# A change to a kernel

A Trainium2 kernel in raw Bass. Each change is traced through the code before it is run; then its result is given, and at the end why.

## The inputs

From the reference program:

~~~python
D_MODEL = 1024
BATCH = 1
SEQ = 2048
DEPTH = 1
D_MIX = D_MODEL
D_ATTN = D_MIX // 2
D_POOL = D_MIX - D_ATTN
HEAD_DIM = 64
N_Q_HEADS = D_ATTN // HEAD_DIM
N_KV_HEADS = 2
Q_PER_KV = N_Q_HEADS // N_KV_HEADS
D_KV = N_KV_HEADS * HEAD_DIM
WINDOW = 128
BLOCK = 128
N_BUCKETS = 32
MAX_DISTANCE = 128
POOL_WINDOWS = (2, 4, 8, 16)
N_POOL_GROUPS = len(POOL_WINDOWS)
POOL_GROUP = D_POOL // N_POOL_GROUPS
D_IN = 2 * D_ATTN + 2 * D_KV + 2 * D_POOL
EPS = 1e-6
NEG = -1e30
D_A = D_MODEL
D_B = D_MODEL
D_MIX_2 = D_A + D_B
N_GROUPS_A = 8
N_HEADS_B = 8
HEAD_DIM_B = D_B // N_HEADS_B
CHUNK = 128
SHORT_CONV = 3
FILTER_EMB = 33
FILTER_HIDDEN = 64
DECAY_TARGET = 1e-2
FAST_DECAY_PCT = 0.3
SLOW_DECAY_PCT = 1.5
D_IN_2 = 4 * D_A + 3 * D_B
_drawn_inputs = setup_inputs
def setup_inputs(seed=0):
    out = dict(first_inputs(seed))
    for name, value in second_inputs(seed + 1).items():
        if name != "x":
            out[name + "_2"] = value
    return out
def setup_inputs(seed=0):
    import zlib
    import numpy as np
    out = dict(_drawn_inputs(seed))
    spreads = {}
    factors = {'attn_sink': 8.0,
     'conv_b_2': 200.0,
     'filt_w1_2': 179.26,
     'filt_b1_2': 200.0,
     'filt_freq1_2': 200.0,
     'filt_w2_2': 168.854,
     'filt_b2_2': 200.0,
     'filt_freq2_2': 200.0,
     'filt_w3_2': 164.152,
     'filt_b3_2': 200.0,
     'filt_freq3_2': 200.0,
     'filt_w_out_2': 157.571,
     'sgu_norm_w_2': 11.095,
     'sgu_norm_b_2': 27.904,
     'sgu_b_2': 5.165,
     'conv_w_2': 2.972,
     'hyena_skip_2': 3.103}
    for name, (base, spread) in spreads.items():
        noise = np.random.default_rng([zlib.crc32(name.encode()), seed]).standard_normal(out[name].shape)
        drawn = base * np.exp(spread * noise) if base else spread * noise
        out[name] = __import__('jax').numpy.asarray(drawn.astype(out[name].dtype))
    for name, factor in factors.items():
        out[name] = (out[name] * factor).astype(out[name].dtype)
    return out
~~~

## The kernel

This version passes the check below. Parts that the changes do not touch are left out, as marked.

~~~python
import math
from contextlib import ExitStack
import concourse.bass as bass
import numpy as np
from concourse import mybir
F32 = mybir.dt.float32
F32R = mybir.dt.float32r
ALU = mybir.AluOpType
ACT = mybir.ActivationFunctionType
AX_X = mybir.AxisListType.X
P = 128
D = 1024
S = 2048
KD = D // P
# ... lines 15 to 45 left out
def filter_row(eng, dst, src, rows, r, loaded):
    k, n = (0, 0) if r == 0 else ((r + 2) // 3, (r + 2) % 3)
    for half in range(2):
        row = bass.AP(src.tensor, (n * rows + k) * S + 1024 * half, [[0, HID], [1, 1024]])
        eng.dma_start(dst[HID * half:HID * half + HID], row).then_inc(loaded, 16)
# ... lines 51 to 104 left out
def first_block(nc, ctx, A, M, WOH, WOL, FH, FL, PS, kept, x1_d, h1_d, h2_d, wv_d):
# ... lines 106 to 253 left out
    def first_sync(sp, ahead_of_last, behind_mix, behind_stores):
        xt = A["x"].rearrange("o (i p) d -> p (o i) d", p=P)
        def tokens(c):
            chunk = slice(X_CHUNKS[c], X_CHUNKS[c + 1])
# ... lines 258 to 275 left out
        for half in range(2):
            p = slice(HID * half, HID * half + HID)
            sp.dma_start(W1[p, 0], A["filt_w1_2"]).then_inc(const_in, 16)
            sp.dma_start(VEC[p], A["filt_vec"]).then_inc(const_in, 16)
        for j, (kind, g, e0) in enumerate(tiles1):
            if j == 0:
                continue
            if 5 <= j < 9:
                h = slice((j - 5) * REL_HEADS, (j - 4) * REL_HEADS)
# ... lines 285 to 340 left out
        for half in range(2):
            p = slice(HID * half, HID * half + HID)
# ... lines 343 to 366 left out
    def first_scalar(s, ahead_of_scale, ahead_of_square, behind_square):
# ... lines 368 to 429 left out
        def features_high(i):
            s.wait_ge(attn_done, 2 * i + 2)
            s.wait_ge(pt_in[i % 2], 16 * (i // 2 + 1))
            if i >= 2:
                s.wait_ge(mix_done, i - 1)
            s.activation(FH[:, i % 2, 0:4], GA[:, :, P * i:P * i + P], ACT.Copy).then_inc(fh_done, 1)
            s.activation(FH[:, i % 2, 4:8], FL[:, i % 2, 4:8].bitcast(F32), ACT.Copy).then_inc(fh_done, 1)
# ... lines 437 to 444 left out
        for st, (n, g) in enumerate(STEPS):
# ... lines 446 to 457 left out
            if st == len(STEPS) - 2:
                s.wait_ge(wo_in, 16 * KD)
                s.wait_ge(scores_done, len(STEPS))
                features_high(0)
                weights_high(0)
        weights_high(1)
        features_high(1)
        for k in range(2, KD):
            weights_high(k)
        for i in range(NT):
# ... lines 468 to 474 left out
            if i + 2 < NT:
                features_high(i + 2)
# ... lines 477 to 495 left out
    def first_vector(v, ahead_of_last):
# ... lines 497 to 613 left out
        def features_low(i):
            v.wait_ge(fh_done, 2 * i + 2)
            v.tensor_tensor(FL[:, i % 2, 0:4], GA[:, :, P * i:P * i + P], FH[:, i % 2, 0:4].bitcast(F32), ALU.subtract)
            v.tensor_tensor(FL[:, i % 2, 4:8], FL[:, i % 2, 4:8].bitcast(F32), FH[:, i % 2, 4:8].bitcast(F32),
                            ALU.subtract).then_inc(fl_done, 1)
        gate(len(STEPS) - 2)
        features_low(0)
# ... lines 621 to 623 left out
        features_low(1)
# ... lines 625 to 630 left out
        for i in range(NT):
# ... lines 632 to 645 left out
            if i + 2 < NT:
                features_low(i + 2)
# ... lines 648 to 834 left out
CH = 256
NCH = D // CH
CC_WORDS = 2 * CH + 32
class Kept:
    def __init__(self, ctx, nc):
# ... lines 840 to 846 left out
        self.ya_stored = [sem("ya_stored%d" % i) for i in range(2)]
        self.y_in = [sem("y_in%d" % i) for i in range(2)]
# ... lines 849 to 852 left out
        self.yh_done = sem("yh_done")
        self.yl_done = sem("yl_done")
EARLY_OPS = 39
def first_layer(v, link, x, vec, bufs, first, last):
# ... lines 857 to 875 left out
    def pair_sum(s_, e, n, part, t, tmp):
        stt(s_, n, -part, t, MUL, ADD)
# ... lines 878 to 880 left out
        stt(tmp, n, -part, tmp, MUL, SUB)
# ... lines 882 to 984 left out
def second_inputs(nc, A, PS, first, first_ctx, CC, HP, kept, h1_d, h2_d, vn_d, bi_d, u_d, gx_d, yb_d, wv_d):
    with ExitStack() as outer:
# ... lines 987 to 1011 left out
        WR = region(6144, 2, 1024)
# ... lines 1013 to 1033 left out
        def row_load(eng, r):
            if r >= 4:
                eng.wait_ge(row_used, r - 3)
            filter_row(eng, ROWS[r % 4], h1_d, HID, r, row_in[r % 4])
# ... lines 1038 to 1063 left out
        def weight_load(eng, w):
            e0 = tiles[weights[w]][2]
            eng.dma_start(WR[:, w % 2].rearrange("p (k e) -> p k e", e=P), wv2[:, :, e0:e0 + P]).then_inc(wr_in[w % 2], 16)
        with ExitStack() as ctx:
# ... lines 1068 to 1087 left out
            def values_sync(sp):
# ... lines 1089 to 1106 left out
                def filter_constants():
                    for half in range(2):
                        p = slice(HID * half, HID * half + HID)
# ... lines 1110 to 1172 left out
            def values_scalar(s_, ahead_of_last):
# ... lines 1174 to 1183 left out
                def features_high(i):
                    s_.wait_ge(hh_in[i % 4], 16 * (i // 4 + 1))
                    if i == 4:
                        s_.wait_ge(first.h1_done, 1)
                    elif i == 8:
                        s_.wait_ge(first.h1_stored, 32)
                        s_.wait_ge(first.hs_transposed, NT)
                    elif i == 12:
                        s_.wait_ge(first.ht_stored, 16 * NT)
                    s_.activation(HX[:, high_at(i)], raw(i), ACT.Copy).then_inc(high_done, 1)
                def ahead_of_scale():
                    values_high(0)
                    features_high(0)
                    features_high(1)
                def ahead_of_square():
                    values_high(1)
                def behind_square():
                    values_high(2)
                    features_high(2)
                    values_high(3)
                    features_high(3)
                first.scalar(s_, ahead_of_scale, ahead_of_square, behind_square)
                features_high(4)
                for s in range(STEPS):
                    if s + 5 < NT:
                        features_high(s + 5)
# ... lines 1210 to 1220 left out
            def values_vector(v, ahead_of_last):
# ... lines 1222 to 1231 left out
                def features_low(i):
                    v.wait_ge(high_done, i + 1)
                    v.tensor_tensor(HX[:, low_at(i)], raw(i), HX[:, high_at(i)].bitcast(F32), ALU.subtract).then_inc(low_done, 1)
                def first_split():
                    values_low(0)
                    features_low(0)
                    features_low(1)
                    values_low(1)
                    values_low(2)
                    features_low(2)
                    values_low(3)
                    features_low(3)
                first.vector(v, first_split)
                for s in range(STEPS):
# ... lines 1246 to 1270 left out
                    if s + 4 < NT:
                        features_low(s + 4)
# ... lines 1273 to 1348 left out
        with ExitStack() as ctx:
# ... lines 1350 to 1383 left out
            def low_ready(eng, w):
                if w < 2:
                    eng.wait_ge(wl_done, NV + w + 1)
                else:
                    eng.wait_ge(low_added, 16 * (w - 1))
# ... lines 1389 to 1392 left out
            def _(sp):
# ... lines 1394 to 1407 left out
                for j, (kind, n, _) in enumerate(tiles):
                    if kind == "u":
                        sp.wait_ge(sgu_done, n + 1)
                        sp.dma_start(yb_d[n], AB[n % 2]).then_inc(yb_stored[n % 2], 16)
# ... lines 1412 to 1449 left out
            def _(s):
# ... lines 1451 to 1460 left out
                for j, (kind, n, _) in enumerate(tiles):
# ... lines 1462 to 1483 left out
                    elif (kind, n) == LAST_TILE:
                        w = CW[:, 8 * CONV.index(kind) + n]
                        s.wait_ge(gx_stored, 16 * (n + 1))
                        for half in range(2):
                            s.wait_ge(last_half_done, half + 1)
                            part = slice(1024 * half, 1024 * half + 1024)
                            s.activation(AB[0][:, part], ps[:, part], ACT.Identity, bias=w[:, 3:4], scale=w[:, 1:2]).then_inc(last_evac, 1)
# ... lines 1491 to 1592 left out
            def _(t):
# ... lines 1594 to 1604 left out
                for j, (kind, n, _) in enumerate(tiles):
# ... lines 1606 to 1615 left out
                    elif kind == "third":
                        t.wait_ge(h2_done, 1)
                        for side in range(2):
                            for c in range(NTC):
                                p = slice(HID * (c // 2), HID * (c // 2) + HID)
# ... lines 1621 to 1646 left out
def reduce_angle(link, v, x, out, tmp):
    link(v.tensor_scalar(tmp, x, float(np.float32(0.5 / math.pi)), MAGIC, ALU.mult, ALU.add))
    link(v.tensor_scalar(tmp, tmp, MAGIC, None, ALU.subtract))
    for i, part in enumerate(TWO_PI):
        dst = out if i == len(TWO_PI) - 1 else x
        link(v.scalar_tensor_tensor(out=dst, in0=tmp, scalar=-part, in1=x, op0=ALU.mult, op1=ALU.add))
# ... lines 1653 to 1657 left out
def long_convolution(nc, A, CC, HP, KX, M, PS, kept, L, gx_d, u_d, ya_d, yb_d):
    with ExitStack() as ctx:
# ... lines 1660 to 1687 left out
        LAST = 2 * NCH - 1
        GX_LAST = region_of(HP, 0, 2, S // 2)
        YR, WR, GP = late_regions(KX)
# ... lines 1691 to 1706 left out
        def lag_of(cc):
            return 2 if cc == NCH - 1 else 1
# ... lines 1709 to 1750 left out
        ya_stored = kept.ya_stored
        block = ctx.enter_context(nc.Block())
        @block.sync
        def _(sp):
            def chunk_constants(cc):
                c0 = CH * cc
                if cc >= 2:
                    sp.wait_ge(k_weighted, 16 * (cc - 1))
                for d in range(2):
                    sp.dma_start(WOC[cc % 2][HID * d:HID * d + HID],
                                 A["filt_w_out_2"][:, D * d + c0:D * d + c0 + CH]).then_inc(chunk_in[cc % 2], 16)
            def channels_in(ug):
                if ug:
                    sp.wait_ge(utr_done, 4 * ug)
                sp.dma_start(UIN, u_d[ug]).then_inc(uin_in, 16)
            def gate_in(ug):
                if ug == LAST:
                    sp.wait_ge(utr_done, 4 * LAST + 4)
                elif ug:
                    sp.wait_ge(ya_stored[(ug - 1) % 2], 16 * ((ug + 1) // 2))
                sp.dma_start(gated(ug), u_d[ug]).then_inc(gu_last_in if ug == LAST else gu_in, 16)
            def gate_half(n):
                ug, half = n // 2, n % 2
                if ug == LAST:
                    sp.wait_ge(kgen_done, 16 * NCH)
                elif n >= 2:
                    sp.wait_ge(gx_used, n - 1)
                sp.dma_start(gate_part(n), gx_d[ug][:, 1024 * half:1024 * half + 1024]).then_inc(gx_last_in if ug == LAST else gx_in[half], 16)
            def gated_out(ug):
                sp.wait_ge(ya_done, ug + 1)
                sp.dma_start(ya_d[ug], gated(ug)).then_inc(ya_stored[ug % 2], 16)
            sp.wait_ge(kept.u_stored, 128)
            channels_in(0)
            for dst, name in ((AF, "c_fwd"), (AFU.rearrange("p a b -> p (a b)"), "c_fwd_u"), (AI, "c_inv"),
                              (SKIP, "hyena_skip_2"), (IDENT, "c_ident")):
                sp.dma_start(dst, A[name]).then_inc(const2_in, 16)
            sp.dma_start(M[:, 0:8192], A["c_fft"]).then_inc(fc_in, 16)
            chunk_constants(1)
            channels_in(1)
            sp.wait_ge(kept.gx_stored, 128)
            for cc in range(NCH):
                gate_in(2 * cc)
                gate_half(4 * cc)
                gate_half(4 * cc + 1)
                if cc + 1 < NCH:
                    if cc + 2 < NCH:
                        chunk_constants(cc + 2)
                    channels_in(2 * cc + 2)
                    channels_in(2 * cc + 3)
                    gate_half(4 * cc + 2)
                    gated_out(2 * cc)
                    gate_in(2 * cc + 1)
                    gate_half(4 * cc + 3)
                    gated_out(2 * cc + 1)
            gate_in(LAST)
            gate_half(2 * LAST)
            gate_half(2 * LAST + 1)
# ... lines 1808 to 1819 stand in the diff
            gated_out(LAST - 1)
            gated_out(LAST)
            for n in range(7, 9):
                sp.wait_ge(kept.wl_done, n - W_SLOTS + 1)
                late_weights(sp, A, WR, n, kept.wo_in)
            sp.wait_ge(ya_stored[0], 16 * NCH)
        @block.gpsimd
        def _(g):
            def absolute_added(kq):
                if kq < 16 or kq % 16 == 0:
                    return
                g.wait_ge(kabs_done, kq + 1)
                if sums_before(kq):
                    g.wait_ge(kabs_summed, 16 * sums_before(kq))
                g.dma_start(KSUM, KABS[kq % 2], accum_op=ALU.add).then_inc(kabs_summed, 16)
            for kq in range(16, 16 * NCH):
                g.wait_ge(k_weighted, kq - 3)
                g.dma_start(DEC[kq % 4], A["c_decay"][kq - 16]).then_inc(decay_in[kq % 4], 16)
                absolute_added(kq - 4)
            for kq in range(16 * NCH - 4, 16 * NCH):
                absolute_added(kq)
        @block.scalar
        def _(s):
            def decays(kq):
                if kq == 0:
                    s.wait_ge(kept.first_in, 64)
                if kq >= 4:
                    s.wait_ge(k_weighted, kq - 3)
                for x in range(2):
                    s.activation(DEC[kq % 4][:, CH * x:CH * x + CH], DELTA, ACT.Exp,
                                 scale=TNEG[:, 2 * kq + x:2 * kq + x + 1]).then_inc(decay_done, 1)
            def absolute(kq):
                cc, j = kq // 16, kq % 16
                s.wait_ge(k_weighted, kq + 1)
                out = KB[cc % 2][:, 512 * j:512 * j + 512]
                if j == 0:
                    if cc:
                        s.wait_ge(l1_done, cc)
                    s.activation(KSUM, out, ACT.Abs).then_inc(kabs_done, 1)
                else:
                    if cc == 0 and j > 2:
                        s.wait_ge(kabs_added, j - 2)
                    elif cc and j <= 2:
                        s.wait_ge(kabs_added, 15)
                        if cc > 1:
                            s.wait_ge(kabs_summed, 16 * 15 * (cc - 1))
                    elif cc:
                        s.wait_ge(kabs_summed, 16 * (sums_before(kq) - 1))
                    s.activation(KABS[j % 2], out, ACT.Abs).then_inc(kabs_done, 1)
            def inputs_out(ug):
                for q in range(4):
                    n = 4 * ug + q
                    s.wait_ge(utr_done, n + 1)
                    if q == 0 and ug:
                        s.wait_ge(au_done, 8 * ug)
                    s.activation(UIP[:, 2 * q:2 * q + 2], PS[:, q % 2, :].rearrange("p (a y c) -> p a y c", a=2, y=2),
                                 ACT.Copy).then_inc(ui_done, 1)
            def skip(ug):
                if ug == LAST:
                    s.wait_ge(gu_last_in, 16)
                else:
                    s.wait_ge(gu_in, 16 * (ug + 1))
                s.activation(gated(ug), gated(ug), ACT.Copy, scale=SKIP[:, ug:ug + 1]).then_inc(skipped, 1)
            def inverse_out(n):
                s.wait_ge(inv_done, n + 1)
                s.activation(UTB[:, n % 16], PS[:, 6, :].rearrange("p (y c) -> p y c", y=2), ACT.Copy).then_inc(z_done, 1)
            decays(0)
            for kq in range(16):
                if kq < 15:
                    decays(kq + 1)
                absolute(kq)
            s.wait_ge(const2_in, 16 * 5)
            inputs_out(0)
            inputs_out(1)
            for cc in range(NCH):
                for p in range(16):
                    n = 16 * cc + p
                    bank, ks = banks_of(n)[0], KS[:, p % 3]
                    s.wait_ge(kf_done, n + 1)
                    if n >= 3:
                        s.wait_ge(pm_done, n - 2)
                    for to in range(2):
                        s.activation(ks[HID * to:HID * to + HID, 0], PS[0:HID, bank, :], ACT.Copy).then_inc(ks_done, 1)
                    for to in range(2):
                        s.activation(ks[HID * to:HID * to + HID, 1], PS[HID:P, bank, :], ACT.Copy,
                                     scale=1.0 - 2.0 * to).then_inc(ks_done, 1)
                    if p == 0:
                        s.wait_ge(ks_done, ks_count(n) - 1)
                        s.activation(ks[0:1, 1, 0:CH], PS[HID:HID + 1, bank, 0:CH], ACT.Copy, scale=-1.0).then_inc(ks_done, 1)
                    if p >= lag_of(cc):
                        inverse_out(n - lag_of(cc))
                    if p:
                        if cc + 1 < NCH:
                            absolute(n + 15)
                        elif p in (12, 13):
                            s.wait_ge(au_done, 64)
                            features_high(s, kept, L, p - 12, 1)
                if cc + 1 == NCH:
                    s.wait_ge(uf_done, 64)
                    inverse_out(16 * cc + 14)
                    weights_high(s, kept, L, 0)
                    weights_high(s, kept, L, 1)
                    inverse_out(16 * cc + 15)
                    s.wait_ge(pm_done, 64)
                    weights_high(s, kept, L, 2)
                    skip(2 * cc)
                    weights_high(s, kept, L, 3)
                    skip(2 * cc + 1)
                    for n in range(4, W_EARLY):
                        weights_high(s, kept, L, n)
                    continue
                absolute(16 * cc + 31)
                for n in range(16 * cc + 16 - lag_of(cc), 16 * cc + 16):
                    inverse_out(n)
                skip(2 * cc)
                inputs_out(2 * cc + 2)
                inputs_out(2 * cc + 3)
                skip(2 * cc + 1)
        @block.vector
        def _(v):
            v.memset(ONES, 1.0).then_inc(ones_set, 1)
            def weighted(kq):
                cc, j = kq // 16, kq % 16
                v.wait_ge(kgen_done, kq + 1)
                if cc:
                    v.wait_ge(decay_in[kq % 4], 16 * ((kq - 16) // 4 + 1))
                else:
                    v.wait_ge(decay_done, 2 * kq + 2)
                if j == 0 and cc >= 2:
                    v.wait_ge(ia_done, 8 * (cc - 1))
                out = KB[cc % 2][:, 512 * j:512 * j + 512]
                v.tensor_tensor(out.rearrange("p (c x) -> p x c", x=2), PS[:, sample_bank(kq), :].rearrange("p (x c) -> p x c", x=2),
                                DEC[kq % 4].rearrange("p (x c) -> p x c", x=2), ALU.mult).then_inc(k_weighted, 1)
            def summed(kq):
                j = kq
                if j:
                    v.wait_ge(kabs_done, kq + 1)
                    if j > 1:
                        v.wait_ge(kabs_added, j - 1)
                    v.tensor_tensor(KSUM, KSUM, KABS[j % 2], ALU.add).then_inc(kabs_added, 1)
            def filter_turned(cc, groups):
                for g in groups:
                    n = 16 * cc + g
                    if g == 0:
                        v.wait_ge(kabs_done, 16 * cc + 16)
                    v.wait_ge(ak_done, n + 1)
                    v.transpose(KTC[cc % 2][:, 16 * g:16 * g + 16], PS[:, n % 4, :]).then_inc(kt_done, 1)
            def inputs_turned(ug):
                ct = ug % 2
                for g in range(4):
                    n = 4 * ug + g
                    v.wait_ge(au_done, 2 * n + 2)
                    if g == 0 and ct == 0 and ug:
                        v.wait_ge(it_done, 2 * ug)
                    v.transpose(UTC[:, P * ct + 32 * g:P * ct + 32 * g + 32],
                                PS[:, 2 * (g % 2):2 * (g % 2) + 2, :].rearrange("p x (c i) -> p c x i", i=16)).then_inc(ut_done, 1)
            def outputs_turned(ug, halves=(0, 1)):
                cc, ct = ug // 2, ug % 2
                v.wait_ge(z_done, 16 * cc + 16)
                for h in halves:
                    c = P * ct + 64 * h
                    v.transpose(KTC[cc % 2][:, c:c + 64], UTC[:, c:c + 64]).then_inc(it_done, 1)
            def norm(cc):
                v.wait_ge(l1_done, cc + 1)
                for ct in range(2):
                    v.tensor_scalar(RL[:, cc % 2, ct:ct + 1], PS[:, 6 + ct, 0:1], 1e-6, None, ALU.add).then_inc(l1_read, 1)
                v.wait_ge(l1_read, 2 * cc + 2)
                v.reciprocal(RL[:, cc % 2], RL[:, cc % 2]).then_inc(rl_done, 1)
            def gate(ug):
                cc = ug // 2
                v.wait_ge(rl_done, cc + 1)
                v.wait_ge(skipped, ug + 1)
                gu = gated(ug).rearrange("p (m i) -> p i m", i=32)
                for q in range(4):
                    v.wait_ge(ia_done, 4 * ug + q + 1)
                    v.scalar_tensor_tensor(out=gu[:, 8 * q:8 * q + 8], in0=PS[:, 4 + q, :].rearrange("p (i m) -> p i m", m=64),
                                           scalar=RL[:, cc % 2, ug % 2:ug % 2 + 1], in1=gu[:, 8 * q:8 * q + 8],
                                           op0=ALU.mult, op1=ALU.add).then_inc(yc_done, 1)
            def gate_product(ug):
                v.wait_ge(yc_done, 4 * ug + 4)
                for half in range(2):
                    if ug == LAST:
                        v.wait_ge(gx_last_in, 32)
                    else:
                        v.wait_ge(gx_in[half], 16 * (ug + 1))
                    part = gated(ug)[:, 1024 * half:1024 * half + 1024]
                    ins = v.tensor_tensor(part, part, gate_part(2 * ug + half), ALU.mult).then_inc(gx_used, 1)
                v.wait_ge(gx_used, 2 * ug + 2)
                v.sem_inc(ya_done, 1)
            for kq in range(16):
                weighted(kq)
                if kq > 1:
                    summed(kq - 2)
            filter_turned(0, range(0, 1))
            summed(14)
            filter_turned(0, range(1, 2))
            summed(15)
            filter_turned(0, range(2, 16))
            norm(0)
            inputs_turned(0)
            inputs_turned(1)
            for cc in range(NCH):
                for p in range(16):
                    n = 16 * cc + p
                    u, ks = PS[:, banks_of(n)[1], :], KS[:, p % 3]
                    v.wait_ge(uf_done, n + 1)
                    v.wait_ge(ks_done, ks_count(n))
                    if n:
                        v.wait_ge(y_done, n)
                    v.tensor_tensor(PM[:, 0], u, ks[:, 0], ALU.mult)
                    v.tensor_tensor(PM[0:HID, 1], u[HID:P], ks[0:HID, 1], ALU.mult)
                    v.tensor_tensor(PM[HID:P, 1], u[0:HID], ks[HID:P, 1], ALU.mult).then_inc(pm_done, 1)
                    v.wait_ge(pm_done, n + 1)
                    v.tensor_tensor(UTB[:, p], PM[:, 0].rearrange("p (y c) -> p y c", y=2),
                                    PM[:, 1].rearrange("p (y c) -> p y c", y=2), ALU.subtract).then_inc(y_done, 1)
                    if cc + 1 < NCH:
                        weighted(n + 16)
                    elif p in (13, 14):
                        features_low(v, kept, L, p - 13, 1)
                if cc + 1 == NCH:
                    weights_low(v, kept, L, 0)
                    weights_low(v, kept, L, 1)
                    outputs_turned(2 * cc)
                    weights_low(v, kept, L, 2)
                    outputs_turned(2 * cc + 1)
                    weights_low(v, kept, L, 3)
                    gate(2 * cc)
                    gate_product(2 * cc)
                    gate(2 * cc + 1)
                    gate_product(2 * cc + 1)
                    for n in range(4, W_EARLY):
                        weights_low(v, kept, L, n)
                    continue
                if cc + 1 < NCH:
                    filter_turned(cc + 1, range(0, 6))
                    outputs_turned(2 * cc, (0,))
                    filter_turned(cc + 1, range(6, 11))
                    outputs_turned(2 * cc, (1,))
                    filter_turned(cc + 1, range(11, 16))
                    norm(cc + 1)
                outputs_turned(2 * cc + 1)
                gate(2 * cc)
                if cc + 1 < NCH:
                    inputs_turned(2 * cc + 2)
                gate_product(2 * cc)
                if cc + 1 < NCH:
                    inputs_turned(2 * cc + 3)
                gate(2 * cc + 1)
                gate_product(2 * cc + 1)
        @block.tensor
        def _(t):
            h3 = H3.rearrange("p (m i) -> p i m", i=32)
            u16 = UIN.rearrange("p (k i) -> p i k", i=16)
            def generate(kq):
                cc, j = kq // 16, kq % 16
                if j == 0:
                    if cc:
                        t.wait_ge(chunk_in[cc % 2], 32 * ((cc + 1) // 2))
                    else:
                        t.wait_ge(kept.first_in, 64)
                if kq >= 16:
                    t.wait_ge(k_weighted, kq)
                elif kq >= 2:
                    t.wait_ge(k_weighted, kq - 1)
                if j == 0 and cc >= 2:
                    t.wait_ge(yc_done, 8 * (cc - 1))
                if j == 0 and cc:
                    t.wait_ge(l1_read, 2 * cc)
                for x in range(2):
                    for d in range(2):
                        p = slice(HID * d, HID * d + HID)
                        ins = t.matmul(PS[p, sample_bank(kq), CH * x:CH * x + CH], h3[p, 2 * j + x], WOC[cc % 2][p],
                                       start=True, stop=True)
                ins.then_inc(kgen_done, 1)
            def filter_first(cc):
                t.wait_ge(k_weighted, 16 * cc + 16)
                if cc:
                    t.wait_ge(pm_done, 16 * cc)
                for g in range(16):
# ... lines 2099 to 2152 left out
            def second_stage(cc):
# ... lines 2154 to 2166 left out
                for p in range(16):
# ... lines 2168 to 2172 left out
                    if cc + 1 < NCH:
# ... lines 2174 to 2176 left out
            def inverse_first(ug):
                cc, ct = ug // 2, ug % 2
                t.wait_ge(it_done, 2 * ug + 2)
                t.wait_ge(z_done, 16 * cc + 16)
                t.wait_ge(l1_read, 2 * cc + (4 if cc + 1 < NCH else 2))
                it = KTB[cc % 2]
                for q in range(4):
                    if ct:
                        t.wait_ge(yc_done, 4 * ug - 3 + q)
                    for x in range(8):
                        i = 8 * q + x
                        ins = t.matmul(PS[:, 4 + q, HID * x:HID * x + HID], it[:, i // 2, i % 2, P * ct:P * ct + P], AI,
                                       start=True, stop=True)
                    ins.then_inc(ia_done, 1)
            for kq in range(16):
                generate(kq)
            t.wait_ge(const2_in, 16 * 5)
            filter_first(0)
            inputs_turn(0)
            inputs_first(0)
            inputs_turn(1)
            inputs_first(1)
            t.wait_ge(fc_in, 16)
            for cc in range(NCH):
                second_stage(cc)
                if cc + 1 == NCH:
                    t.wait_ge(pm_done, 64)
                    first_products(t, kept, L, PS, 0)
                    first_products(t, kept, L, PS, 1)
                    inverse_first(2 * cc)
                    first_products(t, kept, L, PS, 2)
                    inverse_first(2 * cc + 1)
                    for n in range(3, W_EARLY - 1):
                        first_products(t, kept, L, PS, n)
                    continue
                if cc + 1 < NCH:
                    filter_first(cc + 1)
                    inputs_turn(2 * cc + 2)
                inverse_first(2 * cc)
                if cc + 1 < NCH:
                    inputs_first(2 * cc + 2)
                    inputs_turn(2 * cc + 3)
                inverse_first(2 * cc + 1)
                if cc + 1 < NCH:
                    inputs_first(2 * cc + 3)
KY = 2 * KD
W_SLOTS = 3
W_ORDER = list(range(KD, KY)) + list(range(KD))
W_EARLY = 6
ROWS_BEHIND = 3
W_AT = ([2048 * n for n in range(10)] + [25600 + 2048 * n for n in range(4)] + [38912, None])
YH_AT, YL_AT = (34816, 36864), (21504, 23552)
class Late:
    def __init__(self, nc, KX):
        at = [(w, w + 1024) if w is not None else (33792, 20480) for w in W_AT]
        self.WH = [placed(nc, "WH_%d" % n, h, [D], F32R) if h else on_top(nc, "WH_%d" % n, [D], F32R) for n, (h, _) in enumerate(at)]
        self.WL = [placed(nc, "WL_%d" % n, l, [D], F32R) for n, (_, l) in enumerate(at)]
        self.YH = [placed(nc, "YH_%d" % i, YH_AT[i], [KY, P], F32R) for i in range(2)]
        self.YL = [placed(nc, "YL_%d" % i, YL_AT[i], [KY, P], F32R) for i in range(2)]
# ... lines 2236 to 2250 stand in the diff
    s.activation(L.WH[n][:, :], L.WR[:, n % W_SLOTS], ACT.Copy).then_inc(kept.wh_done, 1)
# ... lines 2252 to 2257 stand in the diff
    wh, wl = (w[n][:, TC * half:TC * half + TC] for w in (L.WH, L.WL))
    dst = PS[:, 2 * (i % 4) + half, :]
    t.matmul(dst, yh, wh, start=(n == 0), stop=False)
    t.matmul(dst, yl, wh, start=False, stop=False)
    return t.matmul(dst, yh, wl, start=False, stop=(n == KY - 1))
# ... lines 2263 to 2274 stand in the diff
    return region_of(KX, 0, 2, KY, P), region_of(KX, 2 * KY * P, W_SLOTS, D), region_of(KX, 2 * KY * P + W_SLOTS * D, D)
def output(nc, A, HP, PS, kept, L, x1_d, ya_d, yb_d, out, o_stored):
    with ExitStack() as ctx:
        def sem(name):
            return ctx.enter_context(nc.semaphore(name))
        def sbuf(name, shape, dtype):
            return ctx.enter_context(nc.sbuf_tensor(name, [P] + shape, dtype))
        YR, WR, GP = L.YR, L.WR, L.GP
        X1, JUNK = WR[:, 0:2], WR[:, 2]
        O = region_of(HP, 0, 2, D)
        SSQ, NEGH = placed(nc, "SSQ", 41984, [NT], F32), placed(nc, "NEGH", 41984 + NT, [1], F32)
        wo_in, y_in = kept.wo_in, kept.y_in
        wl_done, yh_done, yl_done = kept.wl_done, kept.yh_done, kept.yl_done
        x1_in = [sem("x1_in%d" % i) for i in range(2)]
        mm_done = sem("mm4_done")
        ssq_done = sem("ssq4_done")
        pool_step = sem("pool4_step")
        rstd_done = sem("rstd4_done")
        scaled = sem("scaled4")
        o_done = sem("o_done")
        block = ctx.enter_context(nc.Block())
# ... lines 2296 to 2307 stand in the diff
            for i in (2, 3):
                features(i)
            sp.wait_ge(wl_done, KY)
            for i in range(NT + 1):
                b = i % 2
                if i < NT:
                    if i >= 2:
                        sp.wait_ge(o_done, i - 1)
# ... lines 2316 to 2322 stand in the diff
            for b in range(2):
                sp.wait_ge(o_stored[b], 16 * NT // 2)
        @block.gpsimd
        def _(g):
            g.memset(NEGH[:], -0.5).then_inc(pool_step, 1)
            for i in range(NT):
                g.wait_ge(ssq_done, i + 1)
                g.tensor_scalar(SSQ[:, i:i + 1], SSQ[:, i:i + 1], 1.0 / D, EPS, ALU.mult, ALU.add).then_inc(pool_step, 1)
                g.wait_ge(pool_step, i + 2)
                g.tensor_tensor(SSQ[:, i:i + 1], SSQ[:, i:i + 1], NEGH[:], ALU.pow).then_inc(rstd_done, 1)
# ... lines 2333 to 2345 stand in the diff
                s.wait_ge(mm_done, i + 1)
                if i + 2 < NT:
                    tile_high(i + 2)
                if i:
                    s.wait_ge(ssq_done, i)
                ps = PS[:, 2 * (i % 4):2 * (i % 4) + 2, :].rearrange("p a b -> p (a b)")
                s.activation(JUNK, ps, ACT.Square, accum_out=SSQ[:, i:i + 1]).then_inc(ssq_done, 1)
# ... lines 2353 to 2364 stand in the diff
                b = i % 2
                ps = PS[:, 2 * (i % 4):2 * (i % 4) + 2, :].rearrange("p a b -> p (a b)")
                if i + 2 < NT:
                    tile_low(i + 2)
                v.wait_ge(rstd_done, i + 1)
                if i >= 2:
                    v.wait_ge(o_stored[b], 16 * (i // 2))
                v.scalar_tensor_tensor(out=O[:, b], in0=ps, scalar=SSQ[:, i:i + 1], in1=GP, op0=ALU.mult,
                                       op1=ALU.mult).then_inc(scaled, 1)
                v.wait_ge(scaled, i + 1)
                v.wait_ge(x1_in[b], 16 * (i // 2 + 1))
                v.tensor_tensor(O[:, b], O[:, b], X1[:, b], ALU.add).then_inc(o_done, 1)
        @block.tensor
# ... lines 2378 to 2384 stand in the diff
                    ins.then_inc(mm_done, 1)
            for n in range(W_EARLY - 1, KY + ROWS_BEHIND):
                if n < KY:
                    row(0, n)
# ... lines 2389 to 2395 stand in the diff
                    for n in range(KY):
                        ins = product(t, L, PS, i, n, half)
                ins.then_inc(mm_done, 1)
def build(nc, A, out):
    with ExitStack() as ctx:
        PS = ctx.enter_context(nc.psum_tensor("PS", [P, 8, 512], F32))
        x1_d = scratch(nc, "x1_scratch", (S, D))
        vn_d = scratch(nc, "vn_scratch", (S, D))
        h1_d = scratch(nc, "h1_scratch", (3, HID, S))
        gx_d = scratch(nc, "gx_scratch", (8, P, S))
        yb_d = scratch(nc, "yb_scratch", (8, P, S))
        u_d = scratch(nc, "u_scratch", (8, P, S))
        ya_d = scratch(nc, "ya_scratch", (8, P, S))
        o_stored = [ctx.enter_context(nc.semaphore("o_stored%d" % i)) for i in range(2)]
        h2_d = scratch(nc, "h2_scratch", (NT, P, KD * P))
        bi_d = scratch(nc, "bi_scratch", (8, P, P))
        kept = Kept(ctx, nc)
        WOH, WOL = placed(nc, "WOH", WOH_AT, [KD, D], F32R), placed(nc, "WOL", WOL_AT, [KD, D], F32R)
        wv_d = scratch(nc, "wv_scratch", (D, TC))
        M = on_top(nc, "M1", [M_WORDS], F32)
        FH, FL = (placed(nc, name, M_WORDS + 2 * KD * P * i, [2, KD, P], F32R) for i, name in enumerate(("FH", "FL")))
        first_ctx = ExitStack()
        first = first_block(nc, first_ctx, A, M, WOH, WOL, FH, FL, PS, kept, x1_d, h1_d, h2_d, wv_d)
        with nc.sbuf_tensor("CC", [P, CC_WORDS], F32) as CC, nc.sbuf_tensor("HP", [P, S], F32) as HP:
            second_inputs(nc, A, PS, first, first_ctx, CC, HP, kept, h1_d, h2_d, vn_d, bi_d, u_d, gx_d, yb_d, wv_d)
            KX = placed(nc, "KX", 42252, [32 * CH], F32)
            L = Late(nc, KX)
            with nc.sbuf_tensor("M3", [P, 42252], F32) as M:
                long_convolution(nc, A, CC, HP, KX, M, PS, kept, L, gx_d, u_d, ya_d, yb_d)
            output(nc, A, HP, PS, kept, L, x1_d, ya_d, yb_d, out, o_stored)
def t5_buckets():
    rel = np.arange(-255, 256)
    n = np.abs(rel)
    nf = np.maximum(n, 1).astype(np.float32)
    big = 8 + (np.log(nf / np.float32(8)) / np.float32(math.log(16.0)) * np.float32(8)).astype(np.int32)
    b = np.where(rel > 0, 16, 0) + np.where(n < 8, n, np.minimum(big, 15))
    onehot = (np.arange(32)[:, None] == b[None, :]) & (n <= P)[None, :]
    mask = np.where(n <= P, 0.0, -1e30)
    return onehot.astype(np.float32), np.broadcast_to(mask, (H, REL)).astype(np.float32).copy()
def fft_constants():
    N = 2 * S
    b = np.arange(32)
    n1 = np.arange(64)[:, None]
    c64 = np.zeros((64, 2, 32))
    c64[:, 0] = np.cos(2 * np.pi * n1 * b / 64)
    c64[:, 1] = -np.sin(2 * np.pi * n1 * b / 64)
    c64[:, 1, 0] = (-1.0) ** n1[:, 0]
    fwd = np.zeros((2, 32, 2, 2, 2, 32))
    for s in range(2):
        fwd[:, :, s, s] = c64.reshape(2, 32, 2, 32)
    inv64 = np.linalg.inv(c64.reshape(64, 64))
    inva = np.zeros((2, 2, 32, 32, 2))
    for s in range(2):
        inva[s, :, :, :, s] = inv64[:, :32].reshape(2, 32, 32)
    k2 = np.arange(64)
    n2 = np.arange(32)[None, :] + 32 * np.arange(2)[:, None]
    strips, inverse = [], []
# ... lines 2453 to 2491 left out
def constants():
# ... lines 2493 to 2513 left out
    later = c["c_delta"].reshape(NCH, 1, 1, 1, CH)[1:]
# ... lines 2515 to 2517 left out
def heads_paired(a, first, axis):
    a = np.array(a)
    at = np.concatenate([np.arange(HD) + first + HD * h for h in HEAD_ORDER])
    to = [slice(None)] * a.ndim
    to[axis] = slice(first, first + H * HD)
# ... lines 2523 to 2556 left out
~~~

## The check

Each version is built for the chip and then run in the instruction-level simulator with its race detector on. The run must end, and the outputs must be finite and agree with the reference within bounds. A version can fail by a data race, a semaphore race, a deadlock, NaN or inf, wrong values, a read of memory that it has not written, or a refusal by the build. The simulator fills memory that was never written with NaN and refuses most reads of bytes that still belong to an earlier tile. The race detector takes semaphore waits and drains, with what follows from them, as order. Queue order serves between TensorE's matmuls and transposes, except in the row-tile case below; on another engine it does not order a compute instruction's write after an earlier compute instruction's read, whatever the distance. It also counts as data races, when nothing orders them, two engines on one PSUM bank and 32-partition quadrant, reads included; two matmuls from different row tiles of one tiling mode into one bank and quadrant; and two Pool instructions in which different Q7 cores both read or both write the same 16 partitions, the cores being counted from each operand's start partition. A wait on an engine's compute instruction covers its earlier compute instructions. Most reads of SBUF or PSUM bytes last written under another tensor's name are refused, padding included.

## Change 1, to the kernel above

~~~diff
--- before.py
+++ after.py
@@ -1808,12 +1808,16 @@
             sp.wait_ge(ia_done, 4 * (LAST - 1))
             for b in range(2):
                 sp.wait_ge(kept.yb_stored[b], 64)
-            late_features(sp, YR, yb_d, 1, 0, kept.y_in)
+            late_features(sp, YR, yb_d, 0, 0, kept.y_in)
             late_weights(sp, A, WR, 0, kept.wo_in)
-            late_features(sp, YR, yb_d, 1, 1, kept.y_in)
+            late_features(sp, YR, yb_d, 0, 1, kept.y_in)
             for n in range(1, W_SLOTS):
                 late_weights(sp, A, WR, n, kept.wo_in)
             sp.dma_start(GP, A["post_norm_w_2"].partition_broadcast(P)).then_inc(kept.gp_in, 16)
+            for b in range(2):
+                sp.wait_ge(ya_stored[b], 16 * (NCH - 1))
+            for i in range(2):
+                late_features(sp, YR, ya_d, 1, i, kept.y_in)
             for n in range(W_SLOTS, 7):
                 sp.wait_ge(kept.wl_done, n - W_SLOTS + 1)
                 late_weights(sp, A, WR, n, kept.wo_in)
@@ -2236,15 +2240,17 @@
         self.YR, self.WR, self.GP = late_regions(KX)
 def place_of(i, k):
     return (k + KD * (i % 2)) % KY
-def part_of(i, half):
-    return slice(place_of(i, KD * half), place_of(i, KD * half) + KD)
-def features_high(s, kept, L, i, half):
-    s.wait_ge(kept.y_in[i], 32 - 16 * half)
-    part = part_of(i, half)
+GROUPS_OF = (slice(KD, KY), slice(0, KD - 2), slice(KD - 2, KD))
+def part_of(i, part):
+    groups = GROUPS_OF[part]
+    return slice(place_of(i, groups.start), place_of(i, groups.start) + groups.stop - groups.start)
+def features_high(s, kept, L, i, n):
+    s.wait_ge(kept.y_in[i], 16 * (n + 1))
+    part = part_of(i, n)
     s.activation(L.YH[i][:, part], L.YR[:, i, part], ACT.Copy).then_inc(kept.yh_done, 1)
-def features_low(v, kept, L, i, half):
-    v.wait_ge(kept.yh_done, 2 - 2 * half + i + 1)
-    part = part_of(i, half)
+def features_low(v, kept, L, i, n):
+    v.wait_ge(kept.yh_done, 2 * n + i + 1)
+    part = part_of(i, n)
     v.tensor_tensor(L.YL[i][:, part], L.YR[:, i, part], L.YH[i][:, part].bitcast(F32), ALU.subtract).then_inc(kept.yl_done, 1)
 def weights_high(s, kept, L, n):
     s.wait_ge(kept.wo_in[n % W_SLOTS], 16 * (n // W_SLOTS + 1))
@@ -2252,6 +2258,8 @@
 def weights_low(v, kept, L, n):
     v.wait_ge(kept.wh_done, n + 1)
     v.tensor_tensor(L.WL[n][:, :], L.WR[:, n % W_SLOTS], L.WH[n][:, :].bitcast(F32), ALU.subtract).then_inc(kept.wl_done, 1)
+def part_with(n):
+    return 0 if n < KD else 1 if n < KY - 2 else 2
 def product(t, L, PS, i, n, half):
     at = place_of(i, W_ORDER[n])
     yh, yl = L.YH[i % 2][:, at], L.YL[i % 2][:, at]
@@ -2263,12 +2271,13 @@
 def first_products(t, kept, L, PS, n):
     t.wait_ge(kept.wl_done, n + 1)
     for i in range(2):
-        t.wait_ge(kept.yl_done, 2 * (n // KD) + i + 1)
+        t.wait_ge(kept.yl_done, 2 * part_with(n) + i + 1)
         for half in range(2):
             ins = product(t, L, PS, i, n, half)
     return ins
-def late_features(eng, YR, yd, half, i, landed):
-    eng.dma_start(YR[:, i % 2, part_of(i, half)], yd.rearrange("k p t -> p k t")[:, :, P * i:P * i + P]).then_inc(landed[i % 2], 16)
+def late_features(eng, YR, yd, n, i, landed):
+    groups = slice(0, KD) if n == 0 else GROUPS_OF[n]
+    eng.dma_start(YR[:, i % 2, part_of(i, n)], yd.rearrange("k p t -> p k t")[:, groups, P * i:P * i + P]).then_inc(landed[i % 2], 16)
 def late_weights(eng, A, WR, n, landed):
     eng.dma_start(WR[:, n % W_SLOTS], A["w_out_2"].rearrange("(k p) e -> k p e", p=P)[W_ORDER[n]]).then_inc(landed[n % W_SLOTS], 16)
 def late_regions(KX):
@@ -2296,12 +2305,13 @@
         @block.sync
         def _(sp):
             def features(i):
-                late_features(sp, YR, ya_d, 0, i, y_in)
-                late_features(sp, YR, yb_d, 1, i, y_in)
+                for groups, yd in ((slice(0, KD), ya_d), (slice(KD, KY), yb_d)):
+                    part = slice(place_of(i, groups.start), place_of(i, groups.start) + KD)
+                    sp.dma_start(YR[:, i % 2, part], yd.rearrange("k p t -> p k t")[:, :, P * i:P * i + P]).then_inc(y_in[i % 2], 16)
             for b in range(2):
                 sp.wait_ge(kept.ya_stored[b], 16 * NCH)
             for i in range(2):
-                late_features(sp, YR, ya_d, 0, i, y_in)
+                late_features(sp, YR, ya_d, 2, i, y_in)
             for n in range(9, KY):
                 sp.wait_ge(wl_done, n - W_SLOTS + 1)
                 late_weights(sp, A, WR, n, wo_in)
@@ -2316,7 +2326,7 @@
                     sp.dma_start(X1[:, b], x1_d[P * i:P * i + P]).then_inc(x1_in[b], 16)
                 if i:
                     if 4 <= i + 2 < NT:
-                        sp.wait_ge(yl_done, i + 3)
+                        sp.wait_ge(yl_done, i + 5)
                         features(i + 2)
                     sp.wait_ge(o_done, i)
                     sp.dma_start(out[0, P * (i - 1):P * i], O[:, (i - 1) % 2]).then_inc(o_stored[(i - 1) % 2], 16)
@@ -2333,13 +2343,13 @@
         @block.scalar
         def _(s):
             def tile_high(i):
-                s.wait_ge(y_in[i % 2], 32 * (i // 2 + 1))
+                s.wait_ge(y_in[i % 2], 32 * (i // 2 + 1) + 16)
                 s.wait_ge(mm_done, i - 1)
                 s.activation(L.YH[i % 2][:, :], YR[:, i % 2], ACT.Copy).then_inc(yh_done, 1)
             for n in range(W_EARLY, KY):
-                if n == KD:
+                if part_with(n) != part_with(n - 1):
                     for i in range(2):
-                        features_high(s, kept, L, i, 0)
+                        features_high(s, kept, L, i, part_with(n))
                 weights_high(s, kept, L, n)
             s.wait_ge(wl_done, KY)
             for i in range(NT):
@@ -2353,12 +2363,12 @@
         @block.vector
         def _(v):
             def tile_low(i):
-                v.wait_ge(yh_done, i + 3)
+                v.wait_ge(yh_done, i + 5)
                 v.tensor_tensor(L.YL[i % 2][:, :], YR[:, i % 2], L.YH[i % 2][:, :].bitcast(F32), ALU.subtract).then_inc(yl_done, 1)
             for n in range(W_EARLY, KY):
-                if n == KD:
+                if part_with(n) != part_with(n - 1):
                     for i in range(2):
-                        features_low(v, kept, L, i, 0)
+                        features_low(v, kept, L, i, part_with(n))
                 weights_low(v, kept, L, n)
             v.wait_ge(kept.gp_in, 16)
             for i in range(NT):
@@ -2378,7 +2388,7 @@
         def _(t):
             def row(i, n):
                 t.wait_ge(wl_done, n + 1)
-                t.wait_ge(yl_done, 2 * (n // KD) + i + 1)
+                t.wait_ge(yl_done, 2 * part_with(n) + i + 1)
                 for half in range(2):
                     ins = product(t, L, PS, i, n, half)
                 if n == KY - 1:
@@ -2389,7 +2399,7 @@
                 if n - ROWS_BEHIND >= W_EARLY - 1:
                     row(1, n - ROWS_BEHIND)
             for i in range(2, NT):
-                t.wait_ge(yl_done, i + 3)
+                t.wait_ge(yl_done, i + 5)
                 if i >= 4:
                     t.wait_ge(scaled, i - 3)
                 for half in range(2):
~~~

### Trace

1. The diff, hunk by hunk.
 - SP in `long_convolution`: the two `yb_d` loads become part 0; new waits on `ya_stored`; two new loads of part 1 from `ya_d` into YR, counted on `y_in`.
 - Helpers: `GROUPS_OF` and `part_of` change, and the argument of `features_high`/`features_low` becomes a part number with new thresholds on `y_in` and `yh_done`.
 - `part_with` is added; `first_products` gets a new `yl_done` threshold; `late_features` slices groups.
 - `output` SP: `features(i)` is written out, part 2 is loaded, and a `yl_done` count moves to i + 5.
 - `output` scalar and vector: tile counts shift, and features run where `part_with` changes.
 - `output` tensor: `row` and the tile loop use new `yl_done` counts.

2. Constants: KD = 8, KY = 16, CH = 256, NCH = 4, LAST = 7, W_EARLY = 6, W_SLOTS = 3. `part_of(0, ·)` gives 8..15, 0..5, 6..7 for parts 0, 1, 2. `part_of(1, ·)` gives 0..7, 8..13, 14..15. Each slot's three parts cover sixteen places without overlap. Part 1 reads `ya_d` groups 0..5 and part 2 reads 6..7, while part 0 reads all eight of `yb_d`. The shapes agree.

3. Are the `ya_d` groups stored when part 1 loads them? The loop calls `gated_out(2 * cc)` and `gated_out(2 * cc + 1)` only for cc = 0, 1, 2, hence ug = 0..5. Each `ya_stored[b]` then has three DMAs issued, total 48, and the new wait is 16 * 3 = 48. `gated_out(6)` comes later on SP, so nothing else fills the count. Closed by `sp.wait_ge(ya_stored[b], 16 * (NCH - 1))`.

4. Can SP stall there? `gated_out(5)` waits for `ya_done` 6, which `gate_product(5)` supplies at the end of the vector's cc = 2 trip. `gate_half(14)` waits for `kgen_done` 64, which generation of cc = 3 supplies earlier. `ia_done` 24 is met by `inverse_first(5)`. SP therefore reaches the part 1 loads while the cc = 3 pass is under way, and no cycle appears on this path.

5. The YR bytes: the new loads fill the places that part 0 left free, in the KX region whose WR and GP pieces this queue already fills behind the same `ia_done` wait. The layout of KB against KX is left out, so this rests on an unseen line and is not used for the verdict.

6. Who calls `features_high` in `long_convolution`? The printed line is `features_high(s, kept, L, p - 12, 1)` at p = 12 and 13 of cc = 3. No hunk covers it: the first hunk ends near line 1819, the second begins at 2236, and the offset stays +4 across the gap. The literal 1 therefore stays. Before, half = 1 meant the `yb_d` half: wait `y_in` 32 − 16 = 16, part KD..KY. Now 1 means part 1: wait `y_in[i]` 16 * 2 = 32, groups 0..5.

7. Does that scalar wait end? `y_in[0]` receives 16 from part 0 and 16 from part 1, total 32, and both loads are issued by SP in this block (step 4). The wait passes, and `yh_done` becomes 1 after i = 0 and 2 after i = 1. The bytes copied are part 1, which did land. YH receives places 0..5 and 8..13 rather than 8..15 and 0..7; what shares 34816..35584 and 37888..38656 at that time is left out.

8. The vector's call `features_low(v, kept, L, p - 13, 1)` is also unchanged. Before: `2 - 2 * half + i + 1` gave 1 and 2. Now `v.wait_ge(kept.yh_done, 2 * n + i + 1)` with n = 1 gives 3 at p = 13 and 4 at p = 14. Which increments can bring `yh_done` to 3? In this block only the two `features_high` calls increment it, ending at 2. The next are `features_high(s, kept, L, i, part_with(n))` and `tile_high` in `output`, whose scalar program follows this block's. Could earlier code have raised it? The old thresholds 1 and 2 for the first two copies would then have meant nothing, and the printed increments all belong to the late features.

9. Can scalar run ahead into `output` and supply the third increment? After p = 15 it meets `s.wait_ge(uf_done, 64)`, then `inverse_out(16 * cc + 14)`, and later `s.wait_ge(pm_done, 64)`. The vector increments `pm_done` in every p trip; stopped inside p = 13 it has given 48 + 14 = 62. Scalar stops at `pm_done` 64 or earlier, so `yh_done` stays 2. The tensor engine also waits for `pm_done` 64 before `first_products`. Nothing frees the vector.

10. `first_products` would in any case wait for `yl_done` 1 and 2 with n < 8, meant for part 0; part 0 is never split now. This confirms that the call sites disagree with the helpers.

11. The output block, briefly: part 2 is split at n = 14, after `weights_low(13)`, giving `wl_done` 14. SP's last wait in its weight loop, n = 15, is `wl_done` 13; then `features(2)` overwrites YR slot 0 and adds to `y_in[0]`. That load is not ordered behind the part 2 reads, and it could help meet the part 2 wait of 48. This is a second fault, a race, but it lies in a block that is never reached. The tile counts themselves agree: `yh_done` 6 before tile 2, then 7 = i + 5; `y_in` 80 = 32 * 2 + 16.

12. Ranking: the vector's wait for `yh_done` 3 with only two increments available fails on every schedule, in the last pass of the convolution. An overlap under the moved YH writes just before it is possible but depends on unprinted placement, and the race in `output` lies behind the stop. The forecast is a hang.

Verdict before the run: it deadlocks (chance of passing: 3 in 100).

### Result

The version deadlocked.

~~~text
DeadlockException: Deadlock detected!
simulate(): machine quiescent with 10 timeline(s) still parked — deadlock:
  Core 0: DVE waits for ACT, ACT waits for PE, PE waits for DVE.
  Core 0: DVE is stuck at I-18828 (TensorTensor, kernel.py:2254): yh_done (Sem121) is 2 and must be >= 3. ACT I-20794 (Activation, kernel.py:2250) would add 1, but comes 17 instructions after I-17729, where ACT is stuck; 17 more instructions would add to it.
  Core 0: ACT is stuck at I-17729 (Activation, kernel.py:1889): inv_done (Sem170) is 62 and must be >= 63. PE I-20423 (Matmult, kernel.py:2154) would add 1, but comes 2 instructions after I-20421, where PE is stuck; 1 more instruction would add to it.
  Core 0: PE is stuck at I-20421 (EventSemaphore, just before kernel.py:2154): y_done (Sem171) is 62 and must be >= 63. DVE I-18836 (TensorTensor, kernel.py:2037) would add 1, but comes 5 instructions after I-18828, where DVE is stuck; 1 more instruction would add to it.
  Core 0: PL is stuck at I-20592 (EventSemaphore, just before kernel.py:2337): barrier_Pool_Activation_PE_DVE_SP_gather (Sem96) is 0 and must be >= 4. ACT I-20583 (Drain, just before ker
~~~

## Trying a fix

Step 8 found it: DVE's wait for `yh_done` 3, held at 2, comes from the literal part 1 at both early calls. Both need part 0. Step 11's missing wait, and the `y_in` increments of parts 1 and 2 unordered behind earlier ones, are mended too. The message is cut at PL.

~~~diff
--- before.py
+++ after.py
@@ -1818,4 +1818,5 @@
                 sp.wait_ge(ya_stored[b], 16 * (NCH - 1))
             for i in range(2):
+                sp.wait_ge(kept.y_in[i], 16)
                 late_features(sp, YR, ya_d, 1, i, kept.y_in)
             for n in range(W_SLOTS, 7):
@@ -1918,5 +1919,5 @@
                         elif p in (12, 13):
                             s.wait_ge(au_done, 64)
-                            features_high(s, kept, L, p - 12, 1)
+                            features_high(s, kept, L, p - 12, 0)
                 if cc + 1 == NCH:
                     s.wait_ge(uf_done, 64)
@@ -2040,5 +2041,5 @@
                         weighted(n + 16)
                     elif p in (13, 14):
-                        features_low(v, kept, L, p - 13, 1)
+                        features_low(v, kept, L, p - 13, 0)
                 if cc + 1 == NCH:
                     weights_low(v, kept, L, 0)
@@ -2312,4 +2313,5 @@
                 sp.wait_ge(kept.ya_stored[b], 16 * NCH)
             for i in range(2):
+                sp.wait_ge(y_in[i], 32)
                 late_features(sp, YR, ya_d, 2, i, y_in)
             for n in range(9, KY):
@@ -2317,4 +2319,5 @@
                 late_weights(sp, A, WR, n, wo_in)
             for i in (2, 3):
+                sp.wait_ge(yl_done, i + 3)
                 features(i)
             sp.wait_ge(wl_done, KY)
~~~

Part 0 makes the early thresholds `y_in` 16, `yh_done` 1 and 2, and `yl_done` 1 and 2. SP now waits for `y_in` 16 and 32 before adding parts 1 and 2, and for `yl_done` 5 and 6 before refilling YR. Each wait needs only work already issued or independent of SP's next load. The remaining risk is an unprinted reader of the part 1 places in KX, or a count in a left-out line; neither looks likely. Chance of passing: 86 in 100.

The patched version passed the check.

The run confirms that the five edits together pass; none was tested alone, and the patched version was not run on a chip. The patch cures the fault and keeps the split. It gives up the overlap of part 0 and part 1 loads on one slot, which a semaphore of its own per part would keep. "from the literal part 1 at both early calls" is false: DVE's threshold 3 comes from the `features_low` call alone; the `features_high` literal chooses the bytes and the `y_in` count.

## Why change 1 failed

The rule comes from the code: a wait must find its increments in instructions that have run or can still be reached. Before the change `2 - 2 * half + i + 1` mapped the same literal 1 to 1 and 2, which two copies supply. A chip would hang too (not run): the Trainium skill's page on debugging hangs lists an unsatisfiable set of semaphore waits as a cause.

The trace in hindsight. Steps 8 and 9 decided the case, and both hold. Step 9 left ACT's stopping place open ("`pm_done` 64 or earlier"); the message settles it in `inverse_out(16 * cc + 14)`, before that wait.

Step 5 left the layout of KB to unprinted lines; the patched version still loads part 1 into the same YR places and passes. Step 7 left the sharing of YH to unprinted lines too. The patched run does not answer that: with part 0 the early copies write places 8..15 of slot 0 and 0..7 of slot 1, not the places that step 7 named. Step 11's second fault recounts: the last weight wait is `wl_done` 13, and part 2 is split after 14. No run shows it in the failing version; the patched version closes it with `sp.wait_ge(yl_done, i + 3)`.

The trace counted `y_in` to 32 in step 7 without asking whether part 1's increments are ordered behind those of part 0. With the calls set to part 0, the wait for 16 would meet that question; the patched version orders them by SP's own wait.

To carry over. When a helper's argument changes meaning and its thresholds change with it, evaluate every call left outside the diff with the new formula, and count the increments that can come before each wait.
